# A change to a kernel

A Trainium2 kernel in raw Bass. Each change is traced through the code before it is run; then its result is given, and at the end why.

## The inputs

From the reference program:

~~~python
D_MODEL = 1024
BATCH = 1
SEQ = 256
DEPTH = 2
HEAD_DIM = 64
D_MIX = D_MODEL
RWKV_HEADS = (3 * D_MIX) // (8 * HEAD_DIM)
D_RWKV = RWKV_HEADS * HEAD_DIM
ATTN_HEADS = (3 * D_MIX) // (8 * HEAD_DIM)
D_ATTN = ATTN_HEADS * HEAD_DIM
D_CONV = D_MIX - D_RWKV - D_ATTN
DECAY_LORA = 32
ICLR_LORA = 32
GATE_LORA = 64
CONV_WIDTH = 31
DILATED_PATTERNS = ((128, 1), (512, 4), (2048, 16))
ATTN_BLOCK = 128
D_FF = 2816
NORM_EPS = 1e-6
RWKV_GN_EPS = 64e-5
CONV_LN_EPS = 1e-5
D_SHIFT = 3 * D_RWKV + DECAY_LORA + ICLR_LORA + GATE_LORA
D_IN = D_SHIFT + 3 * D_ATTN + 2 * D_CONV
DEPTH_2 = 1
GRID_W = 64
CTX_LEN = 256
ROPE_BASE = 10000.0
EPS = 1e-6
BLK = 128
A_HEADS = 8
A_KV_HEADS = 2
WINDOW = 128
SSM_HEADS = 16
SSM_HEADDIM = 64
SSM_INNER = SSM_HEADS * SSM_HEADDIM
SSM_GROUPS = 2
SSM_STATE = 128
SSM_CONV = 3
SSM_CHUNK = 128
SSM_BC = SSM_GROUPS * SSM_STATE
SSM_XBC = SSM_INNER + 2 * SSM_BC
C_HEADS = 8
C_KV_HEADS = 2
FFN_CONV = 3
A_Q_W = A_HEADS * HEAD_DIM
def setup_inputs(seed=0):
    out = dict(first_inputs(seed))
    for name, value in second_inputs(seed + 1).items():
        if name != "x":
            out[name + "_2"] = value
    return out
def setup_inputs(seed=0):
    import zlib
    import numpy as np
    out = dict(_drawn_inputs(seed))
    spreads = {}
    factors = {'rwkv_w2': 4.467,
     'rwkv_k_k': 3.731,
     'rwkv_ln_w': 2.791,
     'rwkv_ln_b': 6.896,
     'attn_q_norm': 5.808,
     'attn_k_norm': 5.654,
     'conv_dw_b': 3.348,
     'conv_ln_b': 7.238,
     'ctx_2': 5.66,
     'b_mod_2': 3.82,
     'norm1_2': 7.196,
     'norm2_2': 5.331,
     'a_sink_2': 8.0,
     'ssm_conv_b_2': 29.576,
     'ssm_D_2': 64.0,
     'ssm_norm_2': 8.0,
     'c_q_norm_2': 8.0,
     'c_k_norm_2': 8.0,
     'ffn_conv_b_2': 8.0}
    for name, (base, spread) in spreads.items():
        noise = np.random.default_rng([zlib.crc32(name.encode()), seed]).standard_normal(out[name].shape)
        drawn = base * np.exp(spread * noise) if base else spread * noise
        out[name] = jnp.asarray(drawn.astype(out[name].dtype))
    for name, factor in factors.items():
        out[name] = (out[name] * factor).astype(out[name].dtype)
    return out
~~~

## The kernel

This version passes the check below. Parts that the changes do not touch are left out, as marked.

~~~python
import math
from collections import namedtuple
from contextlib import ExitStack
import numpy as np
import concourse.bass as bass
import concourse.mybir as mybir
from concourse.alu_op_type import AluOpType as ALU
F32 = mybir.dt.float32
BF16 = mybir.dt.bfloat16
F32R = mybir.dt.float32r
ACT = mybir.ActivationFunctionType
AX = mybir.AxisListType
P = 128
T = 256
DM = 1024
KT = DM // P
FF = 2816
FT = FF // P
DEPTH = 2
HD = 64
NH = 6
# ... lines 22 to 24 left out
NPROB = 2 * NH
# ... lines 26 to 28 left out
LAYER_UNITS = 3 * FT // 2 + 12 + 4 + 4 + 3 * FT // 2
LAST_UNITS = 24 + 28 + 8 + 4 + 3 * FT // 2
NEG = -1.0e30
ARENA = 212832
# ... lines 33 to 41 left out
SP2, SP2_N = _columns([("c", 16), ("b_mod", 48), ("norm1", KT), ("norm2", KT), ("final", KT), ("conv_w", 36),
# ... lines 43 to 46 left out
CL, CL_N = _columns([("cum", 2 * P), ("strict", P), ("incl", P), ("level", 6 * P), ("first", P),
                     ("bias", NH * (P + T))])
CS, CS_N = _columns([("window", 2 * T), ("cos", T), ("sin", T), ("rot", P), ("fwd", 2 * T), ("bwd", 2 * T)])
# ... lines 50 to 55 left out
def constants():
# ... lines 57 to 83 left out
    cs = np.zeros((P, CS_N), np.float32)
# ... lines 85 to 91 left out
    rot = np.zeros((P, P))
# ... lines 93 to 128 left out
for _h in range(NH):
# ... lines 130 to 133 left out
def spread(*streams):
    out = []
    n = max(len(x) for x in streams)
    at = [0] * len(streams)
    for i in range(1, n + 1):
        for k, x in enumerate(streams):
            while at[k] < len(x) and at[k] * n < len(x) * i:
                out.append(x[at[k]])
                at[k] += 1
    return out
# ... lines 144 to 164 left out
            "q_sum": (s.qln, 10 * l + 5 * i + k + 2), "tokens": (s.tok_c, 8 * l + i + 1), "reach": (s.reach_c, 2 * l + i + 1),
            "apply": (s.oc, NH * l + i + 1), "join": (s.join_c, JT * l + i + 1), "center": (s.cv, 3 * l + 1),
            "variance": (s.csq, 2 * l + 2)}[name]
# ... lines 168 to 194 stand in the diff
SCAN = [("cb",)] + [("carry", i) for i in range(8)] + [("rows",)] + DIAG + [("gated",)] + [("y_turn", j) for j in range(KT)]
GATE_PROJ = [("gate_proj", i) for i in range(8, 32)]
SCAN_ORDER = spread(SCAN[:-9], GATE_PROJ) + SCAN[-9:]
SIGNALS = """loaded loaded_mix loaded_last loaded_wide zeroed out square norm_sum norm_root h hh hl hi lo gu sg hid down x
    pj ev rkv side own_v own_a lora sgw kk sgd a_t gate cum kln bin bon pack
    qln qn scm neg sc exp flip pt total oc join_c glu taps conv cv csq cmix
# ... lines 201 to 207 stand in the diff
Signals = namedtuple("Signals", SIGNALS + ["slot"])
def x_ready(s, n, part=3):
    if n < 3 * DEPTH + 1:
        l, k = divmod(n, 3)
        if n == 0:
            return s.loaded, 48
        return [(s.x, 8 * l - 3 + part), (s.x, 8 * l + 1 + part), (s.late_v, 4 * l + 1 + part)][k]
    return {7: (s.loaded, 48), 8: (s.wo_v, KT), 9: (s.x, 8 * DEPTH + 1)}[n]
def norm_bank(ps, n):
    return ps[0 if n in (2, 5) else 7]
# ... lines 218 to 220 left out
    def put(self, name, shape, dt=F32):
        t = self.nc.alloc_sbuf_tensor_at(name, shape, dt, offset=self.at)
        size = 4 if dt in (F32, F32R) else 2
        for n in shape[1:]:
            size *= n
        self.begin[name] = self.at
        self.at += (size + 31) // 32 * 32
        self.made[name] = t
        return t
def place(nc, ctx):
    base = (nc.sbuf_base + 31) // 32 * 32
    ctx.enter_context(nc.sbuf_tensor("arena", [P, ARENA // 4], F32))
# ... lines 233 to 317 left out
    half = NPROB * P * 4
# ... lines 319 to 341 left out
    r.put("nrm", [P, 2, 512])
    r.put("turned", [P, 2, T])
    r.put("b_prob", [P, 2, 2, 4 * P])
    r.put("b_prob_t", [P, 2, 4 * P])
    r.put("b_stat", [P, 2, 8])
    r.put("nsink", [P, 8])
    r.put("xc", [P, 2, DM])
    r.put("bc", [P, 2, 2 * P])
# ... lines 350 to 356 stand in the diff
    r.at = late
    r.put("ysT", [P, KT, T])
    r.put("gates", [P, 24, T])
    s3 = r.at
    r.put("y", [P, 2, DM])
    r.put("cbm", [P, 2, 2, 2 * T])
    r.put("xdt", [P, 2, 2, DM])
# ... lines 364 to 375 left out
    ps = [ctx.enter_context(nc.psum_tensor(f"ps{k}", [P, 512], F32)) for k in range(8)]
    return namedtuple("Buffers", [*out, "ring", "pl", "ps"])(*out.values(), ring, pl, ps)
def three(ap, n):
    return ap.rearrange("p (a b) -> p a b", a=n)
def wide(ap, shape):
    return ap.unsqueeze(1).to_broadcast(shape)
# ... lines 382 to 386 left out
    def one(self):
        self.n += 1
        return 1
# ... lines 390 to 419 left out
def sync_program(nc, b, s, w_layers, w_last):
    sp = nc.sync
    for u in range(DEPTH * LAYER_UNITS + LAST_UNITS):
# ... lines 423 to 425 left out
        src = w_layers[l, i, :, :] if l < DEPTH else w_last[u - DEPTH * LAYER_UNITS, :, :]
        sp.dma_start(b.ring[u % SLOTS][:, :], src).then_inc(s.slot[u % SLOTS], 16)
def landed(eng, s, u):
    eng.wait_ge(s.slot[u % SLOTS], 16 * (u // SLOTS + 1))
# ... lines 430 to 436 left out
def lanes(h):
    return slice(h % 2 * HD, h % 2 * HD + HD)
def halves(ap):
    return ap.rearrange("p j (t s) -> p j t s", t=2)
def column(ap, table, name):
    return ap[:, slice(*table[name])]
def tensor_program(nc, b, s):
    te, ps = nc.tensor, b.ps
    ident, heads, ones = (column(b.c0, C0, k) for k in ("ident", "heads", "ones"))
    def mm(out, lhsT, rhs, start=True, stop=True, group=False):
        return te.matmul(out, lhsT, rhs, start=start, stop=stop, skip_group_check=group)
# ... lines 448 to 484 left out
    def mixer(l):
# ... lines 486 to 576 left out
        def tokens(i):
# ... lines 578 to 582 left out
            for j in range(JT):
                src = (b.rkv[:, 7 + j, t_s], b.arp[:, j, ti, 0, :], b.bd[:, j, t_s], b.kd[:, j, t_s])[which]
# ... lines 585 to 752 left out
    def last():
# ... lines 754 to 780 left out
        def half(u, j):
            return three(b.ring[u % SLOTS][:, :], KT)[:, :, j * P:(j + 1) * P]
        def project(out, w, width):
            for k in range(KT):
                m = mm(out, w[:, k, :], b.hT[:, k, 0:width], start=k == 0, stop=k == KT - 1)
            return m
# ... lines 787 to 789 left out
        for j in range(2):
            project(ps[j][:, :], half(u, j), 2 * T).then_inc(s.lp, 1)
# ... lines 792 to 794 left out
        for ti in range(4):
            for k in range(KT):
                m = mm(ps[2 + ti][:, 0:2 * P], b.hT[:, k, ti * P:(ti + 1) * P], w[:, k, :], start=k == 0, stop=k == KT - 1)
            m.then_inc(s.lp, 1)
        for j in range(8):
            u = unit_of("q", DEPTH, j // 2)
            if j % 2 == 0:
# ... lines 802 to 862 stand in the diff
        def proj(*step, k=0):
            g = PROJ_AT[step, k]
# ... lines 865 to 886 stand in the diff
            bank = turn_bank(("turn", j))
            te.wait_ge(s.xc, j + 1)
            if j < 8:
                for ti in range(4):
                    m = te.transpose(bank[:, ti * P:(ti + 1) * P], b.cout[:, j % 2, ti // 2, (ti % 2) * P:(ti % 2 + 1) * P], ident)
            else:
# ... lines 893 to 905 stand in the diff
            bank = proj("cumsum")
            for g in range(2):
                for ti in range(2):
                    for d in range(2):
                        o = (2 * g + ti) * 32 + d * 16
                        for st in range(2):
                            mm(bank[:, o:o + 16], order[d][:, st, ti * P:(ti + 1) * P], b.da[:, 2 * g + st, d * 16:(d + 1) * 16], start=st == 0, stop=st == 1)
# ... lines 913 to 934 stand in the diff
        def gate_proj(i):
            bank = ps[4 if i % 2 == 0 else 7]
            if i >= 10:
                te.wait_ge(s.gpe, i - 1)
            u = unit_of("gates", DEPTH, (i - 8) // 2)
            if i % 2 == 0:
                landed(te, s, u)
            project(bank[:, 0:T], half(u, i % 2), T).then_inc(s.gp, 1)
# ... lines 943 to 947 left out
        def carry(i):
# ... lines 949 to 951 left out
            mm(ps[2 + i % 2][:, :], b.cT[:, g, ti * P:(ti + 1) * P], b.h0[:, d, g * 512:(g + 1) * 512]).then_inc(s.off, 1)
# ... lines 953 to 958 left out
        def diag(hd):
            if hd >= 2:
                te.wait_ge(s.lmv, hd - 1)
            mm(ps[5 + hd % 2][:, 0:T], ident[0:32, hd:hd + 1].to_broadcast([32, P]), b.arow2[:, hd // 16, :]).then_inc(s.dg, 1)
# ... lines 963 to 1032 left out
def scalar_program(nc, b, s, xT_in, ctxT_in, p_layers, p_wide, p_last, c0_in, cl_in, cs_in, out):
    sc, ps = nc.scalar, b.ps
    act = sc.activation
    own = Tally()
    EPS6, EPS12, EPSG, EPSC, ONE = (b.eps[:, k:k + 1] for k in range(5))
    def settle():
        sc.wait_ge(s.own_a, own.n)
# ... lines 1040 to 1048 left out
    def ffn(f, n):
        def split(kind, c):
            u, src, hi, _ = ffn_part(b, f, kind, c)
# ... lines 1052 to 1075 left out
    def mixer(l):
# ... lines 1077 to 1115 left out
        def cum(j):
            total = side("cum", j)[:, :].rearrange("p (t e s) -> p e t s", t=2, e=2)
# ... lines 1118 to 1138 left out
        def tokens(i):
            bank = side("tokens", i)
            ti, which = divmod(i, 4)
            if which == 1:
                sc.wait_ge(s.first, 3 * l + 3)
                dst, src = b.mb[:, ti:NPROB:2, 0:HD], three(bank[:, 0:NH * HD], NH)
            else:
                dst, src = (b.vtk, None, b.btok, b.ktok)[which][:, ti, :], bank[:, 0:NH * HD]
# ... lines 1147 to 1162 left out
        def soft(h):
# ... lines 1164 to 1168 left out
            act(b.prob[:, d, P:P + T], b.prob[:, d, P:P + T], ACT.Exp, bias=b.stat[:, d, 3:4], scale=1.0,
                accum_out=b.stat[:, d, 5:6]).then_inc(s.exp, 1)
# ... lines 1171 to 1193 left out
        def variance():
            bank = side("variance")
            act(b.rstd[:, :], bank[:, 0:T], ACT.Sqrt, bias=EPSC, scale=1.0 / (2 * P)).then_inc(s.csq, 1)
        def normal():
            for j in range(2):
                sc.wait_ge(s.cv, 3 * l + j + 2)
                act(b.mixT[:, 2 * JT + j, :], b.cc[:, j, :], ACT.Silu, bias=col("cln_b")[:, j:j + 1]).then_inc(s.cmix, 1)
        def solve(i):
            sc.wait_ge(s.solve, JT * l + i + 1)
            act(b.xi[:, 4 * i:4 * i + 4, :], three(ps[i][:, :], 4), ACT.Copy).then_inc(s.solve_c, 1)
        def carry_in(j):
# ... lines 1205 to 1208 left out
            for p in range(2):
                src = ps[4][lanes(p), 0:384].rearrange("p (c j v) -> p c j v", c=2, j=JT)
                act(b.states[lanes(p), 0:3:2, :, p * HD:(p + 1) * HD], src, ACT.Copy).then_inc(s.carry_c, 1)
        def y_norm(ti):
# ... lines 1213 to 1215 left out
            act(b.ystat[:, ti, 2, :], b.ystat[:, ti, 1, :], ACT.Ln, bias=EPSG, scale=1.0 / HD).then_inc(s.own_a, own.one())
            settle()
            act(b.ystat[:, ti, 3, :], b.ystat[:, ti, 2, :], ACT.Exp, scale=-0.5).then_inc(s.yq, 1)
# ... lines 1219 to 1225 left out
    def last():
        act(b.sc[:, :], column(b.pp, SP2, "c"), ACT.Silu).then_inc(s.sc_silu, 1)
        for u in range(24):
# ... lines 1229 to 1231 left out
            act(b.mrows[:, u % 2, :], ps[1 + u % 4][0:2, 0:T], ACT.Copy).then_inc(s.mod_row, 1)
# ... lines 1233 to 1237 left out
        for i in range(14):
            sc.wait_ge(s.lp, i + 1)
            bank = ps[i % 6]
            if i < 2:
                e = act(b.kr[:, i, :], bank[:, :], ACT.Copy)
            elif i < 6:
                e = act(b.vt2[:, i - 2, :], bank[:, 0:2 * P], ACT.Copy)
            else:
                e = act(b.q8[:, i - 6, :], bank[:, 0:T], ACT.Copy)
            e.then_inc(s.lpe, 1)
# ... lines 1248 to 1289 stand in the diff
                sc.wait_ge(s.xfl, j + 1)
                act(b.xs[:, :, j * P:(j + 1) * P], three(ps[7][:, :], 4)[:, 0:2, :], ACT.Copy)
                act(b.xc[:, :, j * P:(j + 1) * P], three(ps[7][:, :], 4)[:, 2:4, :], ACT.Copy).then_inc(s.xev, 1)
            elif j < 10:
                sc.wait_ge(s.xc, j + 1)
                act(b.bT[:, j - 8, :], b.cout[:, d, 0, :], ACT.Copy)
                sc.wait_ge(s.xfl, j + 1)
                act(b.bc[:, :, (j - 8) * P:(j - 7) * P], three(ps[7][:, 0:T], 2), ACT.Copy).then_inc(s.xev, 1)
# ... lines 1298 to 1325 stand in the diff
        def gate_proj(i):
            sc.wait_ge(s.gp, i + 1)
            bank = ps[4 if i % 2 == 0 else 7]
            act(b.gates[:, i - 8, :], bank[:, 0:T], ACT.Copy).then_inc(s.gpe, 1)
        def diag(hd):
            sc.wait_ge(s.lmv, hd + 1)
            act(b.lm[:, hd % 2, :, :], b.lm[:, hd % 2, :, :], ACT.Exp).then_inc(s.lme, 1)
        def gated():
            sc.wait_ge(s.gpe, 8)
            act(b.zs[:, :, :], b.zs[:, :, :], ACT.Silu).then_inc(s.zsilu, 1)
            sc.wait_ge(s.yz, 1)
            for ti in range(2):
                act(b.zs[:, ti, :], b.y[:, ti, :], ACT.Square, accum_out=b.st4[:, ti:ti + 1]).then_inc(s.own_a, own.one())
            settle()
            act(b.st4[:, 2:4], b.st4[:, 0:2], ACT.Sqrt, bias=EPS6, scale=1.0 / DM).then_inc(s.yrt, 1)
# ... lines 1341 to 1344 left out
        sc.wait_ge(s.gpe, 32)
        for br in range(3):
            part = b.gates[:, br * KT:(br + 1) * KT, :]
            act(part, part, ACT.Sigmoid).then_inc(s.gsig, 1)
# ... lines 1349 to 1351 left out
    sc.dma_start(b.cr[:, :], cl_in[:, 0:CL["bias"][0]]).then_inc(s.loaded_mix, 16)
    sc.dma_start(b.bias[:, :], cl_in[:, slice(*CL["bias"])]).then_inc(s.loaded_mix, 16)
    sc.dma_start(b.pl[1][:, :], p_layers[1, :, :]).then_inc(s.loaded_mix, 16)
    sc.dma_start(b.pw[:, :], p_wide[0, :, :]).then_inc(s.loaded_wide, 16)
    sc.dma_start(b.pp[:, :], p_last).then_inc(s.loaded_mix, 16)
# ... lines 1357 to 1372 left out
    sc.dma_start(b.cs[:, :], cs_in).then_inc(s.loaded_last, 16)
# ... lines 1374 to 1383 left out
def vector_program(nc, b, s):
    ve, ps = nc.vector, b.ps
    tt, ts, stt, reduce = ve.tensor_tensor, ve.tensor_scalar, ve.scalar_tensor_tensor, ve.tensor_reduce
    own = Tally()
    def settle():
        ve.wait_ge(s.own_v, own.n)
    def norm(n, dst, src, g, shift=None, each=None):
# ... lines 1391 to 1404 left out
    def ffn(f, n, src, g, shift=None):
# ... lines 1406 to 1412 left out
        def conv_tile(c):
            pad, total = b.fpad[:, c % 2, :], b.fsum[:, c % 2, :]
# ... lines 1415 to 1444 left out
    def mixer(l):
# ... lines 1446 to 1510 left out
        both = b.cr[:, CL["strict"][0]:CL["incl"][1]]
        level = [b.cr[:, CL["level"][0] + k * P:CL["level"][0] + (k + 1) * P] for k in range(6)]
        ident, first_mask = column(b.c0, C0, "ident"), column(b.cr, CL, "first")
# ... lines 1514 to 1538 left out
        def right(k, i):
# ... lines 1540 to 1547 left out
            part = blocks(b.yi[:, q, :].rearrange("p q c -> p (q c)"), w, 1)
            e = tt(part, ps[i][:, 0:4 * CH].rearrange("p (b s) -> p b s", s=w), part, ALU.add)
            if k < 5:
                part = blocks(b.xi[:, q, :].rearrange("p q c -> p (q c)"), w, 0)
                e = tt(part, ps[i][:, 4 * CH:8 * CH].rearrange("p (b s) -> p b s", s=w), part, ALU.add)
            e.then_inc(s.right_v, 1)
        def q_scale(w):
            src = b.qk[:, w * JT:(w + 1) * JT, :]
# ... lines 1556 to 1626 left out
        def y_norm(ti):
            y3 = three(ps[ti][:, 0:NH * HD], NH)
            yc3 = three(b.yc[:, ti, :], NH)
            total, var, rstd = (b.ystat[:, ti, k, :] for k in (0, 1, 3))
# ... lines 1631 to 1640 left out
            tt(yc3, yc3, rstd.unsqueeze(2).to_broadcast(cell), ALU.mult).then_inc(s.yn, 1)
# ... lines 1642 to 1662 left out
    def col2(name):
        return column(b.pp, SP2, name)
    gate1, gate2 = b.mod[:, 16:24], b.mod[:, 40:48]
    def last():
        ve.wait_ge(s.sc_silu, 1)
        for i in range(8):
            u = unit_of("mod", DEPTH, 9 + 2 * i)
            w = three(b.ring[u % SLOTS][:, :], KT)
            total = b.summed[:, i % 2, :]
# ... lines 1672 to 1674 left out
            ts(total, w[:, 0, :], b.sc[:, 0:1], None, ALU.mult).then_inc(s.own_v, own.one())
# ... lines 1676 to 1683 left out
        tt(b.mod[:, :], mod_ps[:, :, 0], col2("b_mod"), ALU.add)
        tt(b.cmod[:, :], mod_ps[:, 0:16, 1], col2("b_mod")[:, 0:16], ALU.add).then_inc(s.own_v, own.one())
        settle()
        stt(b.scale_x[:, :], b.mod[:, 8:16], 1.0, col2("norm1"), ALU.add, ALU.mult)
        stt(b.scale_c[:, :], b.cmod[:, 8:16], 1.0, col2("norm1"), ALU.add, ALU.mult)
        stt(b.scale_2[:, :], b.mod[:, 32:40], 1.0, col2("norm2"), ALU.add, ALU.mult).then_inc(s.mods, 1)
        ve.wait_ge(s.mods, 1)
        norm(6, b.hT[:, :, 0:T], b.xT, b.scale_x, b.mod[:, 0:8])
# ... lines 1692 to 1745 stand in the diff
            ve.wait_ge(s.xpad, j + 1)
            if j >= 2:
                ve.wait_ge(s.xev, j - 1)
            ts(total, b.cpad[:, d, :, 1:T + 1], cw[1], col2("conv_b")[:, j:j + 1], ALU.mult, ALU.add).then_inc(s.own_v, own.one())
            settle()
            stt(total, b.cpad[:, d, :, 0:T], cw[0], total, ALU.mult, ALU.add).then_inc(s.own_v, own.one())
            settle()
# ... lines 1753 to 1761 stand in the diff
            ve.wait_ge(s.ssm_a, 1)
            ts(u_, e_, 2.0, None, ALU.add).then_inc(s.own_v, own.one())
            settle()
            ve.reciprocal(u_, u_).then_inc(s.own_v, own.one())
# ... lines 1766 to 1770 left out
            ts(l_, e_, 1.0 / 15, None, ALU.mult).then_inc(s.own_v, own.one())
            for n in (13, 11, 9, 7, 5, 3):
                settle()
                stt(l_, l_, 1.0 / n, e_, ALU.add, ALU.mult).then_inc(s.own_v, own.one())
            settle()
            stt(l_, l_, 1.0, u_, ALU.add, ALU.mult).then_inc(s.own_v, own.one())
            settle()
            ts(l_, l_, 2.0, None, ALU.mult).then_inc(s.own_v, own.one())
            settle()
            stt(dt_f, dt_f, 0.0, l_, ALU.max, ALU.add).then_inc(s.own_v, own.one())
# ... lines 1781 to 1787 stand in the diff
            for ti in range(2):
                e = tt(b.dec[:, ti, :], proj_bank("cumsum")[:, 128:160], b.acs[:, 2 + ti, :], ALU.subtract)
# ... lines 1790 to 1809 stand in the diff
        def cb():
            for g in range(2):
                ve.wait_ge(s.cb, g + 1)
                for d, mask in enumerate(("fwd", "bwd")):
                    tt(b.cbm[:, d, g, :], ps[g][:, :], column(b.cs, CS, mask), ALU.mult)
# ... lines 1815 to 1821 left out
        def carry(i):
# ... lines 1823 to 1825 left out
            tt(three(b.off[:, :], 8), three(ps[2 + i % 2][:, :], 8),
               b.eac[:, ti, d * 16 + g * 8:d * 16 + (g + 1) * 8].unsqueeze(2).to_broadcast([P, 8, HD]), ALU.mult).then_inc(s.off_v, 1)
# ... lines 1828 to 1844 left out
        def gated():
# ... lines 1846 to 1854 left out
            tt(b.y[:, :, :], b.y[:, :, :], b.zs[:, :, :], ALU.mult).then_inc(s.yz, 1)
            ve.wait_ge(s.yrt, 1)
            ve.reciprocal(b.st4[:, 2:4], b.st4[:, 2:4]).then_inc(s.own_v, own.one())
# ... lines 1858 to 1915 left out
def build(nc, xT_in, ctxT_in, w_layers, w_last, p_layers, p_wide, p_last, c0_in, cl_in, cs_in, out):
    ctx = ExitStack()
# ... lines 1918 to 1944 left out
def kernel(**inputs):
# ... lines 1946 to 1957 left out
        def put(name, v):
            p[:v.shape[0], slice(*LP[name])] = v
# ... lines 1960 to 1968 left out
        put("qn", np.tile(a["attn_q_norm"][l], 2)[:, None])
        put("kn", np.tile(a["attn_k_norm"][l], 2)[:, None])
# ... lines 1971 to 1981 left out
    for n, width in (("a_q", 512), ("a_k", 128), ("a_v", 128), ("z", 1024), ("xbc", 1536), ("dt", 32), ("c_q", 512),
                     ("c_k", 128), ("c_v", 128), ("gates", 3072)):
# ... lines 1984 to 2006 left out
    put2("qn", np.tile(b["c_q_norm"], 2)[:, None])
    put2("kn", np.tile(b["c_k_norm"], 2)[:, None])
# ... lines 2009 to 2012 left out
    c0, cl, cs = constants()
# ... lines 2014 to 2024 left out
~~~

## The check

Each version is built for the chip and then run in the instruction-level simulator with its race detector on. The run must end, and the outputs must be finite and agree with the reference within bounds. A version can fail by a data race, a semaphore race, a deadlock, NaN or inf, wrong values, a read of memory that it has not written, or a refusal by the build. The simulator fills memory that was never written with NaN and refuses most reads of bytes that still belong to an earlier tile.

## Change 1, to the kernel above

~~~diff
--- before.py
+++ after.py
@@ -168,27 +168,49 @@
 def rot_taken(s, l, g):
     name, i, w = ROT_LIST[g]
     return (s.pairs_v, 12 * l + 2 * i + w + 1) if name == "pair" else (s.lowc, 6 * l + 2 * i + w + 1)
-GRID = [("grid_norm", i) for i in range(5)] + [("rope", j) for j in range(10)] + [("b_score", 0)]
-for _h in range(16):
-    GRID += ([("b_score", _h + 1)] if _h < 15 else []) + [("b_flip", _h), ("b_apply", _h)] + ([("b_join", _h // 2)] if _h % 2 else [])
-SSM = []
+ROPES = [8, 0, 1, 2, 3, 9, 4, 5, 6, 7]
+EXTRA = {0: ("rope", 1), 1: ("grid_norm", 0), 2: ("rope", 2), 3: ("grid_norm", 1), 4: ("rope", 3), 5: ("grid_norm", 2), 6: ("rope", 9),
+         7: ("grid_norm", 3), 8: ("rope", 4), 9: ("grid_norm", 4), 10: ("rope", 5), 11: ("rope", 6), 12: ("rope", 7)}
+UNITS = 32
+FILL = [[("dt", 2)], [("dt", 3)]]
+FILL += [[("xbc", j, q)] for j in range(12) for q in range(4)] + [[("z", i, q)] for i in range(8) for q in range(2)]
 for _j in range(12):
-    SSM += [("xbc", _j), ("turn", _j)]
-SSM += [("z", 0), ("dt",), ("z", 1), ("softplus",), ("z", 2), ("cumsum",), ("z", 3), ("xbc_silu",), ("z", 4), ("ctx_state", 0),
-        ("z", 5), ("ctx_state", 1), ("z", 6), ("z", 7)]
-BOTH_ORDER = spread(GRID, SSM)
-PROJ_USES = {"xbc": 1, "z": 1, "dt": 1, "cumsum": 1, "ctx_state": 2}
-PROJ_LIST = [(step, k) for step in BOTH_ORDER for k in range(PROJ_USES.get(step[0], 0))]
+    FILL[4 * _j + 6].append(("pad", _j))
+    FILL[4 * _j + 7].append(("taps3", _j))
+    FILL[4 * _j + 9].append(("turn", _j))
+FILL[2].append(("dt_end",))
+FILL[4].append(("softplus",))
+FILL[8].append(("cumsum",))
+FILL[9].append(("cum_end",))
+FILL[55].append(("silu", 0))
+FILL[56] += [("xw", 0), ("xw", 1)]
+FILL[57] += [("ctx", 0), ("ctx", 1), ("h0", 0), ("silu", 1)]
+FILL[60] += [("xw", 2), ("xw", 3)]
+FILL[61] += [("ctx", 2), ("ctx", 3), ("h0", 1)]
+BOTH_ORDER = [("rope", 8), ("dt", 0), ("rope", 0), ("dt", 1), ("b_score", 0)]
+_left = list(FILL)
+for _u in range(UNITS):
+    BOTH_ORDER += ([("b_score", _u + 1)] if _u + 1 < UNITS else []) + _left.pop(0) + [("b_flip", _u)] + _left.pop(0)
+    BOTH_ORDER += ([("b_apply", _u - 1)] if _u else []) + ([EXTRA[_u]] if _u in EXTRA else [])
+    BOTH_ORDER += [("b_join", _u // 4 - 1)] if _u and _u % 4 == 1 and _u > 4 else []
+BOTH_ORDER += [step for group in _left[:1] for step in group] + [("b_apply", UNITS - 1)] + [step for group in _left[1:] for step in group] + [("b_join", 7)]
+PROJ_LIST = []
+for _step in BOTH_ORDER:
+    if (_step[0] in ("xbc", "z") and _step[2] == 0) or _step in (("dt", 0), ("cumsum",)):
+        PROJ_LIST.append((_step, 0))
+    elif _step in (("ctx", 0), ("ctx", 2)):
+        PROJ_LIST += [(_step, 0), (_step, 1)]
 PROJ_AT = {use: g for g, use in enumerate(PROJ_LIST)}
 def proj_taken(s, g):
     (name, *args), k = PROJ_LIST[g]
     i = args[0] if args else 0
-    return {"xbc": (s.xpad, i + 1), "z": (s.gpe, i + 1), "dt": (s.ssm_v, 1), "cumsum": (s.ssm_v, 4), "ctx_state": (s.h0, 2 * i + k + 1)}[name]
-TURN_LIST = [step for step in BOTH_ORDER if (step[0] == "turn" and step[1] < 10) or step[0] == "b_join"]
+    return {"xbc": (s.xpad, i + 1), "z": (s.gpe, i + 1), "dt": (s.ssm_v, 1), "cumsum": (s.ssm_v, 4), "ctx": (s.h0, i + k + 1)}[name]
+TURN_LIST = [step for step in BOTH_ORDER if (step[0] == "turn" and step[1] < 10) or step[0] in ("b_join", "rope", "grid_norm")]
 TURN_AT = {step: g for g, step in enumerate(TURN_LIST)}
 def turn_taken(s, g):
     name, i = TURN_LIST[g]
-    return (s.xev, i + 1) if name == "turn" else (s.b_join, i + 1)
+    return {"turn": (s.xev, i + 1), "b_join": (s.b_join, i + 1), "rope": (s.rope, ROPES.index(i) + 1 if name == "rope" else 0),
+            "grid_norm": (s.grt, 2 * i + 2)}[name]
 DIAG = [("diag", 0)]
 for _h in range(32):
     DIAG += ([("diag", _h + 1)] if _h < 31 else []) + [("diag_sum", _h)]
@@ -201,7 +223,7 @@
     pairs pairs_v lowm lowc first left_v left left_c right right_v tok_c reach_c
     solve solve_c carry carry_c cleared mt reads reads_v next st_v y_mm yc yq yvar yn yt ymix late late_v
     sc_silu mod mod_row mod_flip mod_sum mods
-    lp lpe gsq gnm grt gn rot rope b_sm b_neg b_exp b_flip b_pt b_pt_v b_om b_oc b_turn b_join
+    lp lpe gsq gnm grt gn rot rope b_sm b_neg b_exp b_flip b_pt b_pt_v b_om b_oc b_turn b_join recip
     xp xpad xc xfl xev dt_mm ssm_v ssm_a acs_mm silu xw h0_mm h0
     gp gpe cb off off_v arow_mm arow dg lmv lme lmm ds zsilu yz yrt yn_last yfl yst gsig mg mg_v mt_last wo wo_v
     cpad csum""".split()
@@ -350,7 +372,7 @@
     r.put("cpad", [P, 2, 2, T + 2])
     r.put("cout", [P, 2, 2, T])
     r.put("dtmp", [P, 3, 128])
-    r.put("xw", [P, DM])
+    r.put("xw", [P, 2, DM])
     r.put("acoef", [P, 32])
     r.put("dec", [P, 2, 32])
     ends.append(r.at)
@@ -802,61 +824,54 @@
                 landed(te, s, u)
             te.wait_ge(s.lpe, j + 1)
             project(ps[j % 6][:, 0:T], half(u, j % 2), T).then_inc(s.lp, 1)
-        def grid_norm(i):
-            te.wait_ge(s.gsq, i + 1)
-            if i == 0:
-                te.wait_ge(s.lpe, 14)
-            if i >= 2:
-                te.wait_ge(s.grt, i - 1)
-            width = 2 * T if i == 0 else T
-            mm(ps[i % 2][:, 0:width], heads, b.nrm[:, i % 2, 0:width]).then_inc(s.gnm, 1)
-        def rope(j):
-            src = b.q8[:, j, :] if j < 8 else b.kr[:, j - 8, 0:T]
-            if j == 0:
-                te.wait_ge(s.grt, 5)
-            if j >= 4:
-                te.wait_ge(s.gn, 5)
-            if j >= 2:
-                te.wait_ge(s.rope, j - 1)
-            mm(ps[j % 2][:, 0:T], column(b.cs, CS, "rot"), src).then_inc(s.rot, 1)
-        def b_score(h):
-            if h == 0:
-                te.wait_ge(s.rope, 10)
-            else:
-                te.wait_ge(s.b_exp, h)
-            br, j, r = h // 8, h // 2, lanes(h)
-            for ti in range(2):
-                if br == 0:
-                    mm(ps[ti][:, 0:T], ident, column(b.cs, CS, "window")[:, ti * T:(ti + 1) * T], start=True, stop=False, group=True)
-                m = mm(ps[ti][:, :], b.q8[r, j, ti * P:(ti + 1) * P], b.kr[r, br, :], start=br == 1, stop=True, group=True)
-            m.then_inc(s.b_sm, 1)
-        def b_flip(h):
-            te.wait_ge(s.b_exp, h + 1)
-            if h:
-                te.wait_ge(s.b_pt, h)
-                te.wait_ge(s.b_pt_v, h)
-            for ti in range(2):
-                for kt in range(4):
-                    m = te.transpose(ps[2 + ti][:, kt * P:(kt + 1) * P], b.b_prob[:, h % 2, ti, kt * P:(kt + 1) * P], ident)
-            m.then_inc(s.b_flip, 1)
-        def b_apply(h):
-            te.wait_ge(s.b_pt, h + 1)
-            te.wait_ge(s.b_pt_v, h + 1)
-            if h:
-                te.wait_ge(s.b_oc, h)
-            o = h // 8 * P + h % 2 * HD
-            for ti in range(2):
-                for kt in range(4):
-                    m = mm(ps[4][:, ti * HD:(ti + 1) * HD], b.b_prob_t[:, ti, kt * P:(kt + 1) * P], b.vt2[:, kt, o:o + HD], start=kt == 0, stop=kt == 3)
-            m.then_inc(s.b_om, 1)
+        te.wait_ge(s.lpe, 14)
         def turn_bank(step):
             g = TURN_AT[step]
             if g:
                 te.wait_ge(*turn_taken(s, g - 1))
             return ps[7]
+        def grid_norm(i):
+            bank = turn_bank(("grid_norm", i))
+            te.wait_ge(s.gsq, i + 1)
+            width = T if i else 2 * T
+            mm(bank[:, 0:width], heads, b.nrm[:, i % 2, 0:width]).then_inc(s.gnm, 1)
+        def rope(j):
+            src = b.q8[:, j, :] if j < 8 else b.kr[:, j - 8, 0:T]
+            bank = turn_bank(("rope", j))
+            if j == 9:
+                te.wait_ge(s.gn, 1)
+            elif 4 <= j < 8:
+                te.wait_ge(s.gn, j - 2)
+            mm(bank[:, 0:T], column(b.cs, CS, "rot"), src).then_inc(s.rot, 1)
+        def b_score(u):
+            h, ti = divmod(u, 2)
+            br, j, r = h // 8, h // 2, lanes(h)
+            te.wait_ge(s.rope, max(ROPES.index(j), ROPES.index(8 + br)) + 1)
+            if u >= 2:
+                te.wait_ge(s.b_exp, u - 1)
+            if br == 0:
+                mm(ps[ti][:, 0:T], ident, column(b.cs, CS, "window")[:, ti * T:(ti + 1) * T], start=True, stop=False, group=True)
+            mm(ps[ti][:, :], b.q8[r, j, ti * P:(ti + 1) * P], b.kr[r, br, :], start=br == 1, stop=True, group=True).then_inc(s.b_sm, 1)
+        def b_flip(u):
+            h, ti = divmod(u, 2)
+            te.wait_ge(s.b_exp, u + 1)
+            if h:
+                te.wait_ge(s.b_pt_v if ti else s.b_pt, h)
+            for kt in range(4):
+                m = te.transpose(ps[2 + ti][:, kt * P:(kt + 1) * P], b.b_prob[:, h % 2, ti, kt * P:(kt + 1) * P], ident)
+            m.then_inc(s.b_flip, 1)
+        def b_apply(u):
+            h, ti = divmod(u, 2)
+            te.wait_ge(s.b_pt_v if ti else s.b_pt, h + 1)
+            if u >= 2:
+                te.wait_ge(s.b_oc, u - 1)
+            o = h // 8 * P + h % 2 * HD
+            for kt in range(4):
+                m = mm(ps[4][:, ti * HD:(ti + 1) * HD], b.b_prob_t[:, ti, kt * P:(kt + 1) * P], b.vt2[:, kt, o:o + HD], start=kt == 0, stop=kt == 3)
+            m.then_inc(s.b_om, 1)
         def b_join(j):
             bank = turn_bank(("b_join", j))
-            te.wait_ge(s.b_oc, 2 * j + 2)
+            te.wait_ge(s.b_oc, 4 * j + 4)
             for ti in range(2):
                 m = te.transpose(bank[:, ti * P:(ti + 1) * P], b.b_otok[:, ti, j * P:(j + 1) * P], ident)
             m.then_inc(s.b_turn, 1)
@@ -865,22 +880,29 @@
             if g >= 2:
                 te.wait_ge(*proj_taken(s, g - 2))
             return ps[5 + g % 2]
-        def xbc(j):
+        banks = {}
+        def xbc(j, q):
             u = unit_of("xbc", DEPTH, j // 2)
-            if j % 2 == 0:
-                landed(te, s, u)
-            if j == 0:
-                te.wait_ge(s.lpe, 14)
-            project(proj("xbc", j)[:, :], half(u, j % 2), 2 * T).then_inc(s.xp, 1)
-        def z_proj(i):
+            if q == 0:
+                banks["xbc"] = proj("xbc", j, 0)
+                if j % 2 == 0:
+                    landed(te, s, u)
+            w = half(u, j % 2)
+            for k in (2 * q, 2 * q + 1):
+                m = mm(banks["xbc"][:, :], w[:, k, :], b.hT[:, k, :], start=k == 0, stop=k == KT - 1)
+            if q == 3:
+                m.then_inc(s.xp, 1)
+        def z_proj(i, q):
             u, ti = unit_of("z", DEPTH, i // 2), i % 2
-            bank = proj("z", i)
-            if ti == 0:
-                landed(te, s, u)
+            if q == 0:
+                banks["z"] = proj("z", i, 0)
+                if ti == 0:
+                    landed(te, s, u)
             w = three(b.ring[u % SLOTS][:, :], KT)
-            for k in range(KT):
-                m = mm(bank[:, 0:T], b.hT[:, k, ti * P:(ti + 1) * P], w[:, k, :], start=k == 0, stop=k == KT - 1)
-            m.then_inc(s.gp, 1)
+            for k in range(4 * q, 4 * q + 4):
+                m = mm(banks["z"][:, 0:T], b.hT[:, k, ti * P:(ti + 1) * P], w[:, k, :], start=k == 0, stop=k == KT - 1)
+            if q:
+                m.then_inc(s.gp, 1)
         def turn(j):
             if j >= 10:
                 return
@@ -893,13 +915,14 @@
                 for ti in range(2):
                     m = te.transpose(bank[:, ti * P:(ti + 1) * P], b.cout[:, j % 2, 1, ti * P:(ti + 1) * P], ident)
             m.then_inc(s.xfl, 1)
-        def dt_proj():
+        def dt_proj(ti):
             w = three(column(b.pp, SP2, "w_dt"), KT)
-            bank = proj("dt")
-            for ti in range(4):
-                for k in range(KT):
-                    m = mm(bank[:, ti * 32:(ti + 1) * 32], b.hT[:, k, ti * P:(ti + 1) * P], w[:, k, :], start=k == 0, stop=k == KT - 1)
-            m.then_inc(s.dt_mm, 1)
+            if ti == 0:
+                banks["dt"] = proj("dt", 0)
+            for k in range(KT):
+                m = mm(banks["dt"][:, ti * 32:(ti + 1) * 32], b.hT[:, k, ti * P:(ti + 1) * P], w[:, k, :], start=k == 0, stop=k == KT - 1)
+            if ti == 3:
+                m.then_inc(s.dt_mm, 1)
         order = [three(column(b.cs, CS, k), 2) for k in ("fwd", "bwd")]
         def cumsum():
             te.wait_ge(s.ssm_v, 2)
@@ -913,22 +936,22 @@
             for st in range(2):
                 m = mm(bank[:, 128:160], ones, b.da[:, 2 + st, :], start=st == 0, stop=st == 1)
             m.then_inc(s.acs_mm, 1)
-        def ctx_state(d):
-            if d == 0:
-                te.wait_ge(s.silu, 2)
-            banks = [proj("ctx_state", d, k=g) for g in range(2)]
-            for ti in range(2):
-                te.wait_ge(s.xw, 2 * d + ti + 1)
-                for g in range(2):
-                    m = mm(banks[g][:, :], b.bc[:, ti, g * P:(g + 1) * P], b.xw[:, g * 512:(g + 1) * 512], start=ti == 0, stop=ti == 1)
-                m.then_inc(s.h0_mm, 1)
+        def ctx(n):
+            d, ti = divmod(n, 2)
+            if ti == 0:
+                banks["ctx"] = [proj("ctx", n, k=g) for g in range(2)]
+            te.wait_ge(s.silu, 2)
+            te.wait_ge(s.xw, n + 1)
+            for g in range(2):
+                m = mm(banks["ctx"][g][:, :], b.bc[:, ti, g * P:(g + 1) * P], b.xw[:, ti, g * 512:(g + 1) * 512], start=ti == 0, stop=ti == 1)
+            m.then_inc(s.h0_mm, 1)
         both = {"grid_norm": grid_norm, "rope": rope, "b_score": b_score, "b_flip": b_flip, "b_apply": b_apply, "b_join": b_join,
-                "xbc": xbc, "z": z_proj, "turn": turn, "dt": dt_proj, "cumsum": cumsum, "ctx_state": ctx_state}
+                "xbc": xbc, "z": z_proj, "turn": turn, "dt": dt_proj, "cumsum": cumsum, "ctx": ctx}
         for name, *args in BOTH_ORDER:
             if name in both:
                 both[name](*args)
         te.wait_ge(s.b_join, 8)
-        te.wait_ge(s.b_exp, 16)
+        te.wait_ge(s.b_exp, 32)
         te.wait_ge(s.h0, 4)
         te.wait_ge(s.silu, 5)
         te.wait_ge(s.gpe, 8)
@@ -1248,42 +1271,46 @@
         def grid_norm(i):
             src, width = (b.q8[:, 3 + i, :], T) if i else (b.kr[:, 1, :], 2 * T)
             buf = b.nrm[:, i % 2, 0:width]
-            if i == 0:
-                sc.wait_ge(s.lpe, 14)
             if i >= 2:
                 sc.wait_ge(s.gn, i - 1)
+            sc.wait_ge(s.lpe, 14)
             act(buf, src, ACT.Square).then_inc(s.gsq, 1)
             sc.wait_ge(s.gnm, i + 1)
-            act(buf, ps[i % 2][:, 0:width], ACT.Sqrt, bias=EPS6, scale=1.0 / HD).then_inc(s.grt, 1)
-        def b_score(h):
+            act(buf, ps[7][:, 0:width], ACT.Ln, bias=EPS6, scale=1.0 / HD).then_inc(s.grt, 1)
+            sc.wait_ge(s.grt, 2 * i + 1)
+            act(buf, buf, ACT.Exp, scale=-0.5).then_inc(s.grt, 1)
+        def b_score(u):
+            h, ti = divmod(u, 2)
             d = h % 2
-            neg = b.b_stat[:, d, 2:4]
-            sc.wait_ge(s.b_neg, h + 1)
-            if h >= 2:
-                sc.wait_ge(s.b_flip, h - 1)
-                sc.wait_ge(s.b_oc, h - 1)
-            for ti in range(2):
-                e = act(b.b_prob[:, d, ti, :], ps[ti][:, :], ACT.Exp, bias=neg[:, ti:ti + 1], scale=HD ** -0.5, accum_out=b.b_stat[:, d, 4 + ti:5 + ti])
+            neg = b.b_stat[:, d, 2 + ti:3 + ti]
+            sc.wait_ge(s.b_neg, u + 1)
+            if u >= 4:
+                sc.wait_ge(s.b_flip, u - 3)
+                sc.wait_ge(s.b_oc, u - 3)
+            e = act(b.b_prob[:, d, ti, :], ps[ti][:, :], ACT.Exp, bias=neg, scale=HD ** -0.5, accum_out=b.b_stat[:, d, 4 + ti:5 + ti])
             if h < 8:
-                e = act(b.b_stat[:, d, 6:8], neg, ACT.Exp, bias=column(b.pp, SP2, "sink")[:, h:h + 1])
+                e = act(b.b_stat[:, d, 6 + ti:7 + ti], neg, ACT.Exp, bias=column(b.pp, SP2, "sink")[:, h:h + 1])
             e.then_inc(s.b_exp, 1)
-        def b_flip(h):
-            sc.wait_ge(s.b_flip, h + 1)
-            if h:
-                sc.wait_ge(s.b_om, h)
+        def b_flip(u):
+            h, ti = divmod(u, 2)
+            if ti:
+                return
+            sc.wait_ge(s.b_flip, u + 1)
+            if u >= 2:
+                sc.wait_ge(s.b_om, u - 1)
             act(b.b_prob_t[:, 0, :], ps[2][:, :], ACT.Copy).then_inc(s.b_pt, 1)
         def b_join(j):
             sc.wait_ge(s.b_turn, j + 1)
             act((b.yaT if j < 4 else b.ygT)[:, j % 4, :], ps[7][:, 0:T], ACT.Copy).then_inc(s.b_join, 1)
         def proj_bank(*step, k=0):
             return ps[5 + PROJ_AT[step, k] % 2]
-        def xbc(j):
+        def pad(j):
             sc.wait_ge(s.xp, j + 1)
             if j >= 2:
                 sc.wait_ge(s.xc, j - 1)
             else:
                 sc.wait_ge(s.zeroed, DEPTH + 2)
-            act(b.cpad[:, j % 2, :, 1:T + 1], three(proj_bank("xbc", j)[:, :], 2), ACT.Copy).then_inc(s.xpad, 1)
+            act(b.cpad[:, j % 2, :, 1:T + 1], three(proj_bank("xbc", j, 0)[:, :], 2), ACT.Copy).then_inc(s.xpad, 1)
         def turn(j):
             d = j % 2
             if j < 8:
@@ -1298,28 +1325,30 @@
             else:
                 sc.wait_ge(s.xc, j + 1)
                 act(b.cT[:, j - 10, :], b.cout[:, d, 0, :], ACT.Copy).then_inc(s.xev, 1)
-        def z_proj(i):
+        def z_proj(i, q):
+            if q == 0:
+                return
             sc.wait_ge(s.gp, i + 1)
-            act(b.zs[:, i % 2, i // 2 * T:(i // 2 + 1) * T], proj_bank("z", i)[:, 0:T], ACT.Copy).then_inc(s.gpe, 1)
-        def dt_proj():
+            act(b.zs[:, i % 2, i // 2 * T:(i // 2 + 1) * T], proj_bank("z", i, 0)[:, 0:T], ACT.Copy).then_inc(s.gpe, 1)
+        def dt_end():
             sc.wait_ge(s.ssm_v, 1)
             act(b.dtmp[:, 0, :], b.dtmp[:, 0, :], ACT.Exp, scale=-1.0).then_inc(s.ssm_a, 1)
             act(b.acoef[:, :], column(b.pp, SP2, "a_log"), ACT.Exp).then_inc(s.ssm_a, 1)
-        def cumsum():
+        def cum_end():
             sc.wait_ge(s.ssm_v, 4)
             act(b.dec[:, :, :], b.dec[:, :, :], ACT.Exp).then_inc(s.ssm_a, 1)
             sc.wait_ge(s.ssm_v, 3)
             act(b.eac[:, :, :], b.acs[:, :, :], ACT.Exp).then_inc(s.ssm_a, 1)
-        def xbc_silu():
+        def silu(part):
             sc.wait_ge(s.xev, 12)
-            for part in (b.xc, b.bc, b.bT, b.cT, b.xs):
-                act(part[:, :, :], part[:, :, :], ACT.Silu).then_inc(s.silu, 1)
-        def ctx_state(d):
+            for t in ((b.xc, b.bc), (b.bT, b.cT, b.xs))[part]:
+                act(t[:, :, :], t[:, :, :], ACT.Silu).then_inc(s.silu, 1)
+        def h0(d):
             sc.wait_ge(s.h0_mm, 2 * d + 2)
             for g in range(2):
-                act(b.h0[:, d, g * 512:(g + 1) * 512], proj_bank("ctx_state", d, k=g)[:, :], ACT.Copy).then_inc(s.h0, 1)
-        both = {"grid_norm": grid_norm, "b_score": b_score, "b_flip": b_flip, "b_join": b_join, "xbc": xbc, "z": z_proj, "turn": turn,
-                "dt": dt_proj, "cumsum": cumsum, "xbc_silu": xbc_silu, "ctx_state": ctx_state}
+                act(b.h0[:, d, g * 512:(g + 1) * 512], proj_bank("ctx", 2 * d, k=g)[:, :], ACT.Copy).then_inc(s.h0, 1)
+        both = {"grid_norm": grid_norm, "b_score": b_score, "b_flip": b_flip, "b_join": b_join, "pad": pad, "z": z_proj, "turn": turn,
+                "dt_end": dt_end, "cum_end": cum_end, "silu": silu, "h0": h0}
         for name, *args in BOTH_ORDER:
             if name in both:
                 both[name](*args)
@@ -1692,54 +1721,55 @@
         norm(7, b.hT[:, :, T:2 * T], b.ctxT, b.scale_c, b.cmod[:, 0:8])
         def grid_norm(i):
             src, width = (b.q8[:, 3 + i, :], T) if i else (b.kr[:, 1, :], 2 * T)
-            buf = b.nrm[:, i % 2, 0:width]
-            ve.wait_ge(s.grt, i + 1)
-            ve.reciprocal(buf, buf).then_inc(s.own_v, own.one())
-            settle()
-            stt(src, src, col2("qn" if i else "kn"), buf, ALU.mult, ALU.mult).then_inc(s.gn, 1)
+            ve.wait_ge(s.grt, 2 * i + 2)
+            stt(src, src, col2("qn" if i else "kn"), b.nrm[:, i % 2, 0:width], ALU.mult, ALU.mult).then_inc(s.gn, 1)
         def rope(j):
+            n = ROPES.index(j)
             src = b.q8[:, j, :] if j < 8 else b.kr[:, j - 8, 0:T]
-            ve.wait_ge(s.rot, j + 1)
-            if j >= 2:
-                ve.wait_ge(s.rope, j - 1)
-            if j == 0:
-                ve.wait_ge(s.gn, 5)
-            tt(b.turned[:, j % 2, :], ps[j % 2][:, 0:T], column(b.cs, CS, "sin"), ALU.mult)
+            ve.wait_ge(s.rot, n + 1)
+            if n >= 2:
+                ve.wait_ge(s.rope, n - 1)
+            if j == 9:
+                ve.wait_ge(s.gn, 1)
+            elif 4 <= j < 8:
+                ve.wait_ge(s.gn, j - 2)
+            tt(b.turned[:, n % 2, :], ps[7][:, 0:T], column(b.cs, CS, "sin"), ALU.mult)
             tt(src, src, column(b.cs, CS, "cos"), ALU.mult).then_inc(s.own_v, own.one())
             settle()
-            tt(src, src, b.turned[:, j % 2, :], ALU.add).then_inc(s.rope, 1)
-        def b_score(h):
-            mx, neg = (b.b_stat[:, h % 2, 2 * k:2 * k + 2] for k in range(2))
-            ve.wait_ge(s.b_sm, h + 1)
-            for ti in range(2):
-                e = reduce(mx[:, ti:ti + 1], ps[ti][:, :], AX.X, ALU.max)
-            e.then_inc(s.own_v, own.one())
-            settle()
-            if h >= 2:
-                ve.wait_ge(s.b_exp, h - 1)
+            tt(src, src, b.turned[:, n % 2, :], ALU.add).then_inc(s.rope, 1)
+        def b_score(u):
+            h, ti = divmod(u, 2)
+            mx, neg = (b.b_stat[:, h % 2, k + ti:k + ti + 1] for k in (0, 2))
+            ve.wait_ge(s.b_sm, u + 1)
+            reduce(mx, ps[ti][:, :], AX.X, ALU.max).then_inc(s.own_v, own.one())
+            settle()
+            if u >= 4:
+                ve.wait_ge(s.b_exp, u - 3)
             if h < 8:
                 ts(neg, mx, -HD ** -0.5, b.nsink[:, h:h + 1], ALU.mult, ALU.min).then_inc(s.b_neg, 1)
             else:
                 ts(neg, mx, -HD ** -0.5, None, ALU.mult).then_inc(s.b_neg, 1)
-        def b_flip(h):
-            ve.wait_ge(s.b_flip, h + 1)
-            if h:
-                ve.wait_ge(s.b_om, h)
-            ve.tensor_copy(b.b_prob_t[:, 1, :], ps[3][:, :]).then_inc(s.b_pt_v, 1)
-            total, e_sink = (b.b_stat[:, h % 2, 2 * k:2 * k + 2] for k in (2, 3))
-            ve.wait_ge(s.b_exp, h + 1)
+        def b_flip(u):
+            h, ti = divmod(u, 2)
+            if ti:
+                ve.wait_ge(s.b_flip, u + 1)
+                if u >= 2:
+                    ve.wait_ge(s.b_om, u - 1)
+                ve.tensor_copy(b.b_prob_t[:, 1, :], ps[3][:, :]).then_inc(s.b_pt_v, 1)
+            total, e_sink = (b.b_stat[:, h % 2, k + ti:k + ti + 1] for k in (4, 6))
+            ve.wait_ge(s.b_exp, u + 1)
             if h < 8:
                 tt(total, total, e_sink, ALU.add).then_inc(s.own_v, own.one())
                 settle()
-            ve.reciprocal(total, total).then_inc(s.own_v, own.one())
-        def b_apply(h):
-            total = b.b_stat[:, h % 2, 4:6]
-            ve.wait_ge(s.b_om, h + 1)
-            settle()
-            tt(b.b_otok[:, :, h * HD:(h + 1) * HD], three(ps[4][:, 0:P], 2), total.unsqueeze(2).to_broadcast([P, 2, HD]), ALU.mult).then_inc(s.b_oc, 1)
+            ve.reciprocal(total, total).then_inc(s.recip, 1)
+        def b_apply(u):
+            h, ti = divmod(u, 2)
+            ve.wait_ge(s.b_om, u + 1)
+            ve.wait_ge(s.recip, u + 1)
+            ts(b.b_otok[:, ti, h * HD:(h + 1) * HD], ps[4][:, ti * HD:(ti + 1) * HD], b.b_stat[:, h % 2, 4 + ti:5 + ti], None, ALU.mult).then_inc(s.b_oc, 1)
         def proj_bank(*step, k=0):
             return ps[5 + PROJ_AT[step, k] % 2]
-        def xbc(j):
+        def taps3(j):
             d = j % 2
             cw = [col2("conv_w")[:, 3 * j + k:3 * j + k + 1] for k in range(3)]
             total = b.cout[:, d, :, :]
@@ -1753,9 +1783,9 @@
             stt(total, b.cpad[:, d, :, 2:T + 2], cw[2], total, ALU.mult, ALU.add).then_inc(s.xc, 1)
         dt_f = b.dt[:, :, :].rearrange("p a b -> p (a b)")
         e_, u_, l_ = b.dtmp[:, 0, :], b.dtmp[:, 1, :], b.dtmp[:, 2, :]
-        def dt_proj():
+        def dt_end():
             ve.wait_ge(s.dt_mm, 1)
-            tt(b.dt[:, :, :], three(proj_bank("dt")[:, 0:128], 4), wide(col2("dt_bias"), [P, 4, 32]), ALU.add).then_inc(s.own_v, own.one())
+            tt(b.dt[:, :, :], three(proj_bank("dt", 0)[:, 0:128], 4), wide(col2("dt_bias"), [P, 4, 32]), ALU.add).then_inc(s.own_v, own.one())
             settle()
             stt(e_, dt_f, -1.0, dt_f, ALU.mult, ALU.max).then_inc(s.ssm_v, 1)
         def softplus():
@@ -1781,7 +1811,7 @@
             settle()
             ve.wait_ge(s.ssm_a, 2)
             stt(b.da[:, :, :], b.dt[:, :, :], -1.0, wide(b.acoef[:, :], [P, 4, 32]), ALU.mult, ALU.mult).then_inc(s.ssm_v, 1)
-        def cumsum():
+        def cum_end():
             ve.wait_ge(s.acs_mm, 1)
             ve.tensor_copy(b.acs[:, :, :], three(proj_bank("cumsum")[:, 0:128], 4)).then_inc(s.ssm_v, 1)
             ve.wait_ge(s.ssm_v, 3)
@@ -1790,20 +1820,20 @@
             e.then_inc(s.ssm_v, 1)
             ve.wait_ge(s.ssm_a, 3)
             tt(b.dec[:, :, :], b.dec[:, :, :], b.dt[:, 2:4, :], ALU.mult).then_inc(s.ssm_v, 1)
-        def ctx_state(d):
+        def xw(n):
+            d, ti = divmod(n, 2)
             ve.wait_ge(s.ssm_v, 5)
             ve.wait_ge(s.silu, 1)
-            for ti in range(2):
-                if d or ti:
-                    ve.wait_ge(s.h0_mm, 2 * d + ti)
-                tt(three(b.xw[:, :], 16), three(b.xc[:, ti, :], 16), b.dec[:, ti, d * 16:(d + 1) * 16].unsqueeze(2).to_broadcast([P, 16, HD]),
-                   ALU.mult).then_inc(s.xw, 1)
+            if d:
+                ve.wait_ge(s.h0_mm, n - 1)
+            tt(three(b.xw[:, ti, :], 16), three(b.xc[:, ti, :], 16), b.dec[:, ti, d * 16:(d + 1) * 16].unsqueeze(2).to_broadcast([P, 16, HD]),
+               ALU.mult).then_inc(s.xw, 1)
         ve.wait_ge(s.lpe, 14)
         ts(b.nsink[:, :], col2("sink"), -1.0, None, ALU.mult)
         ve.memset(b.cpad[:, :, :, :], 0.0).then_inc(s.zeroed, 1)
         ve.wait_ge(s.zeroed, DEPTH + 2)
-        both = {"grid_norm": grid_norm, "rope": rope, "b_score": b_score, "b_flip": b_flip, "b_apply": b_apply, "xbc": xbc, "dt": dt_proj,
-                "softplus": softplus, "cumsum": cumsum, "ctx_state": ctx_state}
+        both = {"grid_norm": grid_norm, "rope": rope, "b_score": b_score, "b_flip": b_flip, "b_apply": b_apply, "taps3": taps3, "dt_end": dt_end,
+                "softplus": softplus, "cum_end": cum_end, "xw": xw}
         for name, *args in BOTH_ORDER:
             if name in both:
                 both[name](*args)
~~~

### Trace

1. Hunks in order.
   - Schedule: `BOTH_ORDER` is rebuilt from `FILL`, `EXTRA` and `UNITS = 32`. `PROJ_LIST` (ps[5], ps[6]) and `TURN_LIST` (ps[7]) change with it.
   - Semaphore `recip` is added.
   - `xw` grows to [P, 2, DM].
   - Tensor program: rope and grid_norm move to ps[7]. Attention is split by ti over ps[0..4]. xbc, z and dt are split into quarters, halves and tiles. `ctx` replaces `ctx_state`.
   - Scalar program: grid_norm uses Ln then Exp, `grt` counts two per step, and `pad`, `silu`, `h0` are separate steps.
   - Vector program: per-unit softmax, `taps3`, `xw`, and `b_apply` through `ts`.

2. Schedule size. `FILL` holds 2 + 48 + 16 = 66 groups, 32 units pop 64, and the tail places groups 64 and 65, which are z(7,0) and z(7,1). The last offsets are pad 11 at 50, taps3 11 at 51 and turn 11 at 53, before `("silu", 0)` at 55. No index overruns and no step is lost.

3. Are projection banks reused safely?
   - g0 is dt (ps[5]), g1 xbc0 (ps[6]), g2 xbc1 (ps[5], waits `ssm_v` 1), g3 cumsum (ps[6], waits `xpad` 1), g4 xbc2 (ps[5], waits `xpad` 2), g5 xbc3 (ps[6], waits `ssm_v` 4).
   - cumsum comes at group 8, in the middle of xbc1, but xbc1 accumulates in ps[5].
   - xbc2 waits for pad 1, listed just behind it. Pad 1 is Scalar work needing `xp` 2 from xbc(1,3) at group 9, so there is no cycle.

4. Context states.
   - Group 57 runs z(3,1), ctx 0, ctx 1, h0 0. ctx 0 takes two banks after z2 and z3, waiting `gpe` 3 and 4. z4 and z5 wait `h0` 1 and 2.
   - xw(2) waits `h0_mm` 1 and xw(3) waits `h0_mm` 2, so each half of `xw` is overwritten only after its matmul.
   - `te.wait_ge(s.silu, 2)` covers bc, and `ve.wait_ge(s.silu, 1)` covers xc.

5. Does ps[7] have one user at a time? The order is rope 8, 0, 1, grid_norm 0, rope 2, grid_norm 1, rope 3 and so on, matching `ROPES`. Each next user waits on `turn_taken`. For grid_norm that is `2 * i + 2`, past the Ln that reads the bank at `2 * i + 1`. Rope 9 waits `gn` 1, and ropes 4 to 7 wait `gn` 2 to 5, the counts for q8[4] to q8[7]. nrm is rewritten only after `gn` i-1. This is closed.

6. Scores and statistics.
   - b_score(u) writes ps[ti] after `b_exp` u-1, meaning unit u-2 has left that bank. At u=2 the wait is 1, at u=16 it is 15, at u=31 it is 30.
   - Unit 16 needs ropes 9 and 4, placed in iterations 6 and 8, before iteration 15.
   - Slots of b_stat repeat every four units. Vector waits `b_exp` u-3 before writing neg, and Scalar waits `b_flip` and `b_oc` u-3 before writing b_prob and total.
   - `recip` orders the reciprocal before the scalar operand of `ts`. That pointer is fp32 [P, 1], and a PSUM input is legal on Vector.

7. Flips. ps[2] belongs to ti=0 and Scalar, ps[3] to ti=1 and Vector. The waits `b_pt` or `b_pt_v` ≥ h release them. Writes into b_prob_t wait `b_om` u-1, which is unit u-2, the previous user of the same half. These are separate banks, so the split is clean.

8. The apply step keeps both tiles in one bank. Tensor writes `ps[4][:, ti * HD:(ti + 1) * HD]` after `if u >= 2: te.wait_ge(s.b_oc, u - 1)`. Vector reads the same form in `ts(b.b_otok...)` and increments `b_oc`. For unit 1 there is no `b_oc` wait at all; for unit 2 the wait is 1, so only unit 0 is known read; for unit 31 it is 30, so unit 30 may still be being read. The columns differ, 0:64 against 64:128, but bank and partitions are the same.

9. Could another wait order Vector's b_apply(0) before Tensor's b_apply(1)?
   - Vector's iteration 1 is b_score(2), dt_end, b_flip(1), then b_apply(0), then grid_norm 0.
   - Tensor after its b_apply(0): grid_norm 0 waits `rope` 3, from Vector's iteration 0, and `gsq` 1 from Scalar. b_score(3) waits `b_exp` 2. b_flip(2) waits `b_exp` 3 and `b_pt` 1. b_apply(1) waits `b_pt_v` 1.
   - `b_exp` 3 needs `b_neg` 3, from Vector's b_score(2), ahead of b_apply(0). `b_pt_v` 1 comes from Vector's b_flip(1), also ahead.
   - Scalar's b_score(2) skips its `b_oc` wait because u < 4. xbc(0,2) and xbc(0,3) add no wait.
   No chain passes through `b_oc` 1.

10. Does the column split excuse this? The Trainium skill's page "PSUM — Partial Sum Buffer" states that a TensorE write and a VectorE read on one bank and quadrant at the same time raise a collision even at disjoint columns, and that guarding goes by bank and quadrant. The replaced code waited `b_oc` h before every later apply, so it had no such overlap. The accumulation bits are not the trouble, since unit u-1's group is complete before the next start. The unordered access is the defect.

11. Remaining places.
   - b_join j waits `b_oc` 4j+4: 4 at iteration 5, 32 at the tail, matching its four units.
   - The Vector and Scalar halves of `cum_end` alternate through `ssm_v` 4 and `ssm_a` 3 without a cycle.
   - Tensor's hoisted `te.wait_ge(s.lpe, 14)` covers dt's ps[5] and the vt2 reads.
   - The 4096 added bytes per partition of `xw` cannot be totalled, because region lines are left out.

12. Weighing: values and progress look sound, and no deadlock was found. The one fault is ps[4], first met between Vector's read of unit 0 and Tensor's write of unit 1, unordered by semaphores although timing may keep them apart. A detector that goes by PSUM bank would report it; one that compares only bytes would let it through. The forecast is a data race by bank conflict, with real doubt about the detector's granularity.

Verdict before the run: it fails with a data race (chance of passing: 42 in 100).

### Result

The version failed with a data race.

~~~text
PsumBankConflict: PSUM bank conflict (core 0): DVE READ(ps4) and the earlier PE WRITE(ps4) both use PSUM bank 4, partitions 0-31, and nothing orders them: the earlier instruction is PE instruction #8315 and engine DVE is only synchronized with PE instructions through #8303.
Prior Instruction I-10048 :  PE Matmult wait:S[b_pt_v]>=1 out=[dt.float32@ps4_set+64:[[512, 128], [1, 64]]] in=[dt.float32@vt2_147_set:[[1024, 128], [1, 64]], dt.float32@b_prob_t_153_set+512:[[1024, 128], [1, 128]]] start_tensor_calc=True stop_tensor_calc=False tile_size=(128, 128) tile_position=(0, 0) 
Current Instruction I-17505 : DVE TensorScalarPtr wait:S[recip]>=1 out=[dt.float32@b_otok_149_set:[[2048, 128], [1, 64]]] in=[dt.float32@ps4_set:[[512, 128], [1, 64]], dt.float32@b_stat_154_set+4:[[16, 128], [1, 1]]] op0=AluOpType.mult reverse0=False op1=AluOpType.bypass reverse1=False apply_transpose=False is_tensor_scalar_addr=False is_scalar_tensor_tensor=False is_tensor_tensor_scan=False negate_second_output=False  update:S[b_oc]++1
~~~

## Trying a fix

Steps 8 to 10 found this fault. PE's `ps4_set+64` matmul, waiting `b_pt_v` >= 1, is unit 1's; DVE's read of `ps4_set`, waiting `recip` >= 1, is unit 0's. DVE has seen PE through #8303, not #8315. Tensor's apply must wait for every earlier `b_oc`.

~~~diff
--- before.py
+++ after.py
@@ -864,6 +864,6 @@
             h, ti = divmod(u, 2)
             te.wait_ge(s.b_pt_v if ti else s.b_pt, h + 1)
-            if u >= 2:
-                te.wait_ge(s.b_oc, u - 1)
+            if u:
+                te.wait_ge(s.b_oc, u)
             o = h // 8 * P + h % 2 * HD
             for kt in range(4):
~~~

Unit u now starts in ps[4] only after `b_oc` u, so Vector has read units 0 to u-1; `b_om` u+1 orders the other direction. Vector's b_apply(u-1) precedes b_apply(u) in `BOTH_ORDER`, and its needs are issued earlier, so no cycle appears. Counts run from 1 to 31. Other printed banks have complete waits. The remaining risk is a later fault in the rebuilt schedule, likely through left-out region or ring lines. Chance of passing: 85 in 100.

The patched version passed the check.

The run confirms that `if u:` with `te.wait_ge(s.b_oc, u)` orders every apply after the previous unit's read, and that no later fault was hidden in what the check covers; the patched version was not run on a chip. The patch cures the fault. It gives up the overlap of one unit's apply matmuls with Vector's read of the other half, and keeps the split by ti.

## Why change 1 failed

The PSUM page of the Trainium skill decides the case: disjoint columns of one bank and quadrant still collide, so the guard must go by bank × quadrant, and the two halves of ps[4] are not two buffers. Before the change, one `b_apply(h)` ran both halves' matmul groups, and `te.wait_ge(s.b_oc, h)` stood before each later step. By that page a TensorE write and a VectorE read that meet there at the same time raise `PSUM_COLLISION`, and colliding readers mostly get wrong data.

The trace in hindsight. The forecast was right. Steps 8 and 9 hold, and step 10 brought the deciding rule. The result settles step 12's doubt about a detector that "compares only bytes": it goes by bank and partitions.

Step 5 is false in "The order is rope 8, 0, 1, grid_norm 0, rope 2, grid_norm 1, rope 3 and so on, matching `ROPES`" as a list of the users of ps[7]: `FILL[4 * _j + 9].append(("turn", _j))` puts turn 0 in iteration 4, between grid_norm 1 and rope 3. The ropes alone do give 8, 0, 1, 2, 3, 9, 4, 5, 6, 7, which is `ROPES`, and `turn_taken` covers the turns too, so its conclusion about ps[7] stands.

Step 11 left the growth of `xw` open because region lines are left out; the patched version keeps that growth and passes.

To carry over. When a change gives column halves of one PSUM bank separate waits, check that accesses by two different engines to the same bank and 32-partition quadrant are still ordered, whichever columns each of them uses. Here that means that each TensorE write waits for the last VectorE read of either half.
